# A change to a kernel

A Trainium2 kernel in raw Bass for eight cores. Each change is traced through the code before it is run; then its result is given, and at the end why.

## The inputs

From the reference program:

~~~python
D_MODEL = 2048
BATCH = 8
SEQ = 2048
DEPTH = 1
GRID_W = 64
Q_BLOCK = 128
A_HEADS = 8
A_HEAD_DIM = 64
A_V_DIM = 2 * A_HEAD_DIM
A_WIDTH = A_HEADS * A_V_DIM
B_HEADS = 8
B_KV_HEADS = 2
B_GROUP = B_HEADS // B_KV_HEADS
B_HEAD_DIM = 128
B_WIDTH = B_HEADS * B_HEAD_DIM
ROPE_SECTION = B_HEAD_DIM // 2
ROPE_THETA = 10000.0
N_BRANCHES = 2
IN_SIZES = (
    A_HEADS * 2 * A_HEAD_DIM,
    A_HEADS * 2 * A_HEAD_DIM,
    A_WIDTH,
    A_WIDTH,
    B_HEADS * B_HEAD_DIM,
    B_KV_HEADS * B_HEAD_DIM,
    B_KV_HEADS * B_HEAD_DIM,
    B_WIDTH,
    N_BRANCHES * D_MODEL,
)
IN_COLS = sum(IN_SIZES)
NORM_EPS = 1e-6
def setup_inputs(seed: int = 0) -> dict:
    key = jax.random.key(seed)
    ks = jax.random.split(key, 16)
    f32 = jnp.float32
    def gain(k, n):
        return (jnp.ones((DEPTH, n), f32) + 0.01 * jax.random.normal(k, (DEPTH, n), f32))
    return {
        "x": jax.random.normal(ks[0], (BATCH, SEQ, D_MODEL), f32),
        "norm_g": gain(ks[1], D_MODEL),
        "w_in": jax.random.normal(ks[2], (DEPTH, D_MODEL, IN_COLS), f32) * D_MODEL ** -0.5,
        "a_lambda_q1": 0.1 * jax.random.normal(ks[3], (DEPTH, A_HEAD_DIM), f32),
        "a_lambda_k1": 0.1 * jax.random.normal(ks[4], (DEPTH, A_HEAD_DIM), f32),
        "a_lambda_q2": 0.1 * jax.random.normal(ks[5], (DEPTH, A_HEAD_DIM), f32),
        "a_lambda_k2": 0.1 * jax.random.normal(ks[6], (DEPTH, A_HEAD_DIM), f32),
        "a_subln_g": gain(ks[7], A_V_DIM),
        "b_qnorm_g": gain(ks[8], B_HEAD_DIM),
        "b_knorm_g": gain(ks[9], B_HEAD_DIM),
        "w_proj_a": jax.random.normal(ks[10], (DEPTH, A_WIDTH, D_MODEL), f32) * A_WIDTH ** -0.5,
        "w_proj_b": jax.random.normal(ks[11], (DEPTH, B_WIDTH, D_MODEL), f32) * B_WIDTH ** -0.5,
        "w_out": jax.random.normal(ks[12], (DEPTH, D_MODEL, D_MODEL), f32) * D_MODEL ** -0.5,
        "final_g": jnp.ones((D_MODEL,), f32) + 0.01 * jax.random.normal(ks[13], (D_MODEL,), f32),
    }
~~~

## The kernel

This version passes the check below. Parts that the changes do not touch are left out, as marked.

~~~python
import math
from contextlib import ExitStack
import numpy as np
import concourse.bass as bass
import concourse.mybir as mybir
from concourse.bass_utils import run_bass_kernel_spmd
F32 = mybir.dt.float32
BF16 = mybir.dt.bfloat16
U8 = mybir.dt.uint8
AF = mybir.ActivationFunctionType
ALU = mybir.AluOpType
AX = mybir.AxisListType
S = 2048
D = 2048
KC = 16
NB = 16
BS = 512
INC = 10752
OFF_AV, OFF_BV = 2048, 5376
EPS = 1e-6
GRID_W = 64
NROW = BS // GRID_W
LAM_INIT = 0.8 - 0.6 * math.exp(0.0)
NW = 4
NX = 7
LEAD = 7
# ... lines 27 to 34 stand in the diff
class Counts:
    def __init__(self, sems, known):
        self.sems = sems
        self.total = {}
        self.value = {}
        self.known = known
    def up(self, name, key, by=1):
        self.total[name] = self.total.get(name, 0) + by
        self.value[(name, key)] = self.total[name]
        return self.sems[name], by
    def of(self, name, key):
        return self.sems[name], (self.known[(name, key)] if self.known else 1)
class Eng:
    def __init__(self, eng):
        self.eng = eng
        self.seen = {}
    def wait_ge(self, sem, value):
        if self.seen.get(id(sem), 0) < value:
            self.seen[id(sem)] = value
            self.eng.wait_ge(sem, value)
def fill_order():
    out = []
    for h in range(8):
        k, q = ("k", "q") if h < 7 else ("kB", "qB")
        n = h + 1 if h < 7 else 0
        prev = [("pv", 8 * (h - 1) + j) if h else None for j in (6, 7)]
        pv = [("pv", 8 * h + j) for j in range(6)]
        row = [("q", h, 3), prev[0], (k, n, 0), prev[1], ("g", h, 0), (k, n, 1), pv[0], (k, n, 2), pv[1],
                    ("g", h, 1), pv[2], (k, n, 3), pv[3], (q, n, 0), ("g", h, 2), pv[4], (q, n, 1), pv[5],
                    (q, n, 2), ("g", h, 3)]
        out.append([x for x in row if x != ("qB", 0, 2)])
    for h in range(8):
        J = 64 + 8 * h
        row = [("qB", h, 2), ("pv", J - 2), ("gB", h, 0), ("pv", J - 1), ("qB", h, 3), ("pv", J), ("gB", h, 1),
               ("pv", J + 1), ("qB", h + 1, 0), ("pv", J + 2), ("gB", h, 2), ("pv", J + 3), ("qB", h + 1, 1),
               ("pv", J + 4), ("gB", h, 3), ("pv", J + 5)]
        if h == 0:
            row[3], row[4] = row[4], row[3]
        if h in (1, 2):
            row.insert(3, ("kB", 1, 2 * h - 2))
# ... lines 75 to 101 stand in the diff
        return h * 16 + u // 4, u // 2 % 2, u % 2
    return 128 + h * 16 + u // 2, 0, u % 2
def last_row(T):
    return T * 4 + 3 if T < 128 else 512 + (T - 128) * 2 + 1
def stage0_order():
# ... lines 107 to 119 stand in the diff
    free = {4: 0.0, 5: 0.0, 6: 0.0}
    for n, x in enumerate(stage0_order()):
        b = 4 + n % 3
        bank[x], before[x], last[b] = b, last[b], x
    def take(x, until):
# ... lines 125 to 132 stand in the diff
            if kind == "r":
                take(("w", x), i + 3.2)
    return bank, before, last
BANK, BEFORE, BANK_LAST = place_banks()
SQ_BEFORE, RS_BEFORE, E_BEFORE, KP_BEFORE, KP_SLOT = {}, {}, {}, {}, {}
def chain_uses():
    sq = rs = e = None
    kp, n = {0: None, 1: None}, 0
    for i in range(NR):
        for x in DONE[i]:
            if x[0] == "pv" and x[1] < 64:
                SQ_BEFORE[("n", x[1])], sq = sq, ("n", x[1])
            elif x[0] in ("kB", "qB"):
                SQ_BEFORE[("r", x)], sq = sq, ("r", x)
                s, n = (n % 2, n + 1) if i >= 544 else (0, 0)
                KP_SLOT[x], KP_BEFORE[x], kp[s] = s, kp[s], x
                assert KP_BEFORE[x] is None or i - DONE_ROW[KP_BEFORE[x]] >= AUX_LAG + 2
            elif x[0] in ("g", "gB"):
                E_BEFORE[x], e = e, x
        for a in AUX[i]:
            RS_BEFORE[a], rs = rs, a
chain_uses()
def weight_order():
    out = [("k", 0), ("q", 0)]
    for h in range(8):
        out += [("k", h + 1), ("g", h), ("q", h + 1)] if h < 7 else [("kB", 0), ("g", 7), ("qB", 0)]
    for h in range(8):
        out += [("gB", h)] + ([("qB", h + 1)] if h < 7 else [])
    for half in range(2):
        for c in range(16):
            out += [(x, half, c) for x in ("ga", "gb", "yz")]
    return out
WORDER = weight_order()
WSLOT = {k: i % NW for i, k in enumerate(WORDER)}
N_RING = len([k for k in WORDER if k[0] not in ("ga", "gb", "yz")])
def program(nc, known):
    def din(name, shape):
        return nc.dram_tensor(name, list(shape), F32, kind="ExternalInput").ap()
    x_d = din("x", [S, D])
    win_d = din("w_in", [74, 128, KC * 128])
    wv_d = din("w_v", [2, 128, KC * 512])
    wvb_d = din("w_vb", [128, KC * 256])
    wp_d = din("w_proj", [16, 128, KC * 128])
    wout_d = din("w_out", [4, 128, KC * 512])
    pcol_d = din("pcol", [128, 3])
    lamv_d = din("lamv", [128, 256])
    ng_d = din("ngb", [128, D])
    fg_d = din("fgb", [128, D])
    cid_d = din("cident", [128, 512])
    qaug_d = din("qaug", [64, S])
# ... lines 183 to 189 stand in the diff
    up, of = C.up, C.of
    def sb(name, cols, dt=BF16):
        return nc.alloc_sbuf_tensor(name, [128, cols], dt).ap()
    U = [sb("u0", KC * 1024), sb("u1", KC * 1024)]
    U3 = [u.rearrange("p (k s) -> p k s", k=KC) for u in U]
    VR = sb("vr", 9 * 2048)
    VR4 = VR.rearrange("p (s n d) -> p s n d", s=9, n=NB)
    KXR = sb("kx", 4 * 2048)
    QXR = sb("qx", 2 * 2048)
    P2R = sb("p2", 2 * 2048)
    VB = sb("vb", 2 * 2048)
    VB4 = VB.rearrange("p (g n d) -> p g n d", g=2, n=NB)
    P1S = sb("p1", 3 * 2048 + 4 * BS)
    WR = sb("wr", NW * KC * 128)
    W4 = WR.rearrange("p (n k c) -> p n k c", n=NW, k=KC)
    TMP = sb("tmp", 9216, U8)
    WTR = sb("wt", 3 * KC * 256)
# ... lines 207 to 214 left out
    gains = {"qB": PCOL[:, 1:2], "kB": PCOL[:, 2:3]}
# ... lines 216 to 218 left out
    def asum(T, m, half):
        c = 16 + 4 * (T % 4) + 2 * m + half
        return SMALL[:, c:c + 1]
    KX = [[KXR[:, (2 * b + m) * 2048:(2 * b + m + 1) * 2048] for m in range(2)] for b in range(2)]
    QX = [QXR[:, m * 2048:(m + 1) * 2048] for m in range(2)]
# ... lines 224 to 226 left out
    WT = [WTR[:, i * 4096:(i + 1) * 4096].rearrange("p (k q) -> p k q", k=NB) for i in range(3)]
# ... lines 228 to 233 left out
    qT = QX[0]
    kT = [KX[0][0], VR[:, 8 * 2048:9 * 2048]]
    WKB1 = P2[0].rearrange("p (k c) -> p k c", k=KC)
    oag = [VR[:, h * 2048:(h + 1) * 2048] for h in range(8)]
    obg = [KX[0][1], KX[1][0], KX[1][1], QX[1], KX[0][0], VB[:, 0:2048], P2[0], P2[1]]
    xs = [WTR[:, i * 4096:(i + 1) * 4096].bitcast(F32) for i in range(2)]
    xb = P1[0:2]
# ... lines 241 to 243 left out
    WV = [[WR[:, 4096:8192], P1S[:, 4096:8192]], [KXR[:, 4096:8192], WTR[:, 8192:12288]]]
    WV = [[w.rearrange("p (k c) -> p k c", k=8) for w in ws] for ws in WV]
    WVB = TMP[:, 0:8192].bitcast(BF16).rearrange("p (k c) -> p k c", k=KC)
# ... lines 247 to 249 left out
    WO = [[P1[2], P1S[:, 6144:8192], QX[0], VB[:, 2048:4096]],
          [VR[:, i * 2048:(i + 1) * 2048] for i in range(4)],
          [VR[:, i * 2048:(i + 1) * 2048] for i in range(4, 8)],
          [KXR[:, i * 2048:(i + 1) * 2048] for i in range(4)]]
    WO = [[w.rearrange("p (k c) -> p k c", k=4) for w in ws] for ws in WO]
# ... lines 255 to 257 left out
    JK = VR[:, 8 * 2048:8 * 2048 + BS]
# ... lines 259 to 263 left out
    def u_tokens(kc, t0, n):
        return U3[t0 // 1024][:, kc, t0 % 1024:t0 % 1024 + n]
    def m_of(ts, kc):
        t0 = ts * 128 % 1024
        return (mT0[kc] if ts < 8 else U3[0][:, kc, :])[:, t0:t0 + 128]
    OUT = [(ts, ob) for ob in range(4) for ts in range(LEAD)] + [(ts, ob) for ts in range(LEAD, NB) for ob in range(4)]
    def tensor_program(eng):
        pe = Eng(eng)
        def wait_bank(x):
# ... lines 273 to 277 left out
            elif b[0] == "v1":
                pe.wait_ge(*of("vd", b))
            elif b[0] in ("k", "q"):
                pe.wait_ge(*of("kv", b))
            elif b[0] in ("g", "gB"):
                pe.wait_ge(*of("sg", b))
            elif b[0] in ("kB", "qB"):
                pe.wait_ge(*of("sq", b))
            elif b[0] in ("n", "r"):
# ... lines 287 to 305 stand in the diff
            nb = x[1]
            pe.wait_ge(*of("dt%d" % (nb % 2), ("x", nb)))
            for kc in range(KC):
# ... lines 309 to 342 stand in the diff
            h, t = T // 16, T % 16
# ... lines 344 to 350 stand in the diff
                ps = PS[2 * (i % 2) + ch % 2]
                q0, k0 = t * 128, ch * 512
                def qk(hi, c0, c1, **flags):
                    return eng.matmul(ps[:, c0:c1], lhsT=QX[m][0:hi, q0:q0 + 128], rhs=KX[h % 2][m][0:hi, k0 + c0:k0 + c1], **flags)
                if ch < t // 4:
                    r = qk(96, 0, 512, start=True, stop=True)
                elif ch > t // 4:
# ... lines 358 to 365 left out
        def scores_b(i):
            T, m, half = tile_of(i)
# ... lines 368 to 370 left out
            pe.wait_ge(*of("ro", ("kB", gk, 3)))
            pe.wait_ge(*of("ro", ("qB", h, t // 4)))
            for ch in (2 * half, 2 * half + 1):
# ... lines 374 to 376 left out
        def sums(kind, x):
            wait_bank((kind, x))
            if kind == "n":
                pe.wait_ge(*of("qd", x))
                eng.matmul(PS[BANK[("n", x)]][:, 0:256], lhsT=ones, rhs=SQ[:, 0:256], start=True, stop=True).then_inc(*up("nr", ("n", x)))
            else:
                pe.wait_ge(*of("sq", x))
                eng.matmul(PS[BANK[("r", x)]][:, :], lhsT=ones, rhs=SQ, start=True, stop=True)
                wait_bank(("w", x))
                pe.wait_ge(*of("kp", x))
                eng.matmul(PS[BANK[("w", x)]][:, :], lhsT=swapm, rhs=KP[KP_SLOT[x]], start=True, stop=True).then_inc(*up("nr", ("r", x)))
        for i in range(NR):
            if i < 512:
# ... lines 390 to 400 stand in the diff
            half, c, tb = n // 32, n // 2 % 16, n % 2
            j = (0 if n % 2 else 4) + (x == "gb")
            key = (x, half, c)
            if n >= 2:
                pe.wait_ge(*of("gt", (n - 2, x)))
            pe.wait_ge(*of("dw%d" % WSLOT[key], key))
            for kc in range(KC):
                r = eng.matmul(PS[j][:, :], lhsT=W4[:, WSLOT[key], kc, :], rhs=u_tokens(kc, half * 1024 + tb * BS, BS),
                               start=(kc == 0), stop=(kc == KC - 1))
            r.then_inc(*up("pj", (x, n)))
        def branch(n, x):
            half, c, tb = n // 32, n // 2 % 16, n % 2
            j = (0 if n % 2 else 4) + (2 if x == "y" else 3)
            key = ("yz", half, c)
            src, k0 = (oag, 0) if x == "y" else (obg, 8)
            t0 = half * 1024 + tb * BS
            if n >= 2:
                pe.wait_ge(*of("mm", (n - 2, x)))
            if x == "y":
                pe.wait_ge(*of("ep", 63))
            else:
                pe.wait_ge(*of("oc", 127))
            pe.wait_ge(*of("dw%d" % WSLOT[key], key))
            for kc in range(8):
                r = eng.matmul(PS[j][:, :], lhsT=W4[:, WSLOT[key], k0 + kc, :], rhs=src[kc][:, t0:t0 + BS],
                               start=(kc == 0), stop=(kc == 7))
            r.then_inc(*up("pj", (x, n)))
        for j in (4, 5, 6):
            b = BANK_LAST[j]
            if b[0] in ("g", "gB"):
                pe.wait_ge(*of("sg", b))
            elif b[0] in ("n", "r"):
                pe.wait_ge(*of("ln", b))
            elif b[0] == "w":
                pe.wait_ge(*of("sw", b[1]))
# ... lines 436 to 448 stand in the diff
                gate(n, "ga")
                gate(n, "gb")
            branch(n, "y")
            branch(n, "z")
        for g, (ts, ob) in enumerate(OUT):
            if g < 8:
                pe.wait_ge(*of("mg", 62 + g // 4))
                pe.wait_ge(*of("gt", (62 + g // 4, "gb")))
            else:
                pe.wait_ge(*of("ad", g - 8))
            pe.wait_ge(*of("dwo%d" % ob, 3 if ob == 0 else 0))
            if ts >= 8:
                pe.wait_ge(*of("mg", 63))
            for kc in range(KC):
                r = eng.matmul(PS[(g + 4) % 8][:, :], lhsT=m_of(ts, kc), rhs=WO[ob][kc // 4][:, kc % 4, :],
                               start=(kc == 0), stop=(kc == KC - 1))
            r.then_inc(*up("ot", g))
    def scalar_program(eng):
        act = Eng(eng)
        act.wait_ge(*of("sm", "prod"))
        eng.activation(out=ev, in_=prod, func=AF.Exp).then_inc(*up("nm", "ev"))
        def norm_x(nb):
            ss, ln, rr = (SSQ[:, k * NB + nb:k * NB + nb + 1] for k in range(3))
# ... lines 472 to 481 left out
        for nb in range(NB):
            if nb + 2 < NB:
                norm_x(nb + 2)
            act.wait_ge(*of("pj", ("v0", nb)))
            eng.activation(out=VR4[:, 1:5, nb, :], in_=PS[BANK[("v0", nb)]].rearrange("p (s d) -> p s d", s=4),
                           func=AF.Copy).then_inc(*up("ve", ("v0", nb)))
            act.wait_ge(*of("pj", ("vb", nb)))
            eng.activation(out=VB4[:, :, nb, :], in_=PS[BANK[("vb", nb)]][:, 0:256].rearrange("p (s d) -> p s d", s=2),
                           func=AF.Copy).then_inc(*up("ve", ("vb", nb)))
        def exp_row(i):
            T, m, half = tile_of(i)
            act.wait_ge(*of("sc", i))
            if T >= 128:
                dst, scale = P1[T % 3], 128.0 ** -0.5
            else:
                dst, scale = (P2[T % 2] if m else P1[T % 3]), 2.0 ** (-(T // 16 + 1))
            if m == 0 and half == 0 and T >= 3:
                act.wait_ge(*of("dt%d" % (T % 3), T - 3))
            if m == 0 and half == 0 and T < 3:
                act.wait_ge(*of("dt0", ("x", 14)))
                act.wait_ge(*of("dt1", ("x", 15)))
            if m == 1 and half == 0 and T >= 2:
                act.wait_ge(*of("wn", T - 2))
            eng.activation(out=dst[:, half * 1024:(half + 1) * 1024], in_=pair(i), func=AF.Exp, scale=float(scale),
                           accum_out=asum(T, m, half)).then_inc(*up("ex", i))
        def silu_exp(x):
            act.wait_ge(*of("pj", x))
            if E_BEFORE[x] is not None:
                act.wait_ge(*of("sg", E_BEFORE[x]))
# ... lines 511 to 515 left out
        def square(x):
            act.wait_ge(*of("pj", x))
            act.wait_ge(*of("kp", x))
# ... lines 519 to 521 left out
        def rsqrt_of(a):
# ... lines 523 to 525 left out
            if b is not None and b[0] == "n":
                act.wait_ge(*of("ep", b[1]))
            elif b is not None:
                act.wait_ge(*of("ro", b[1]))
# ... lines 530 to 532 left out
        def after(i):
# ... lines 534 to 538 left out
            for a in AUX[i]:
                rsqrt_of(a)
        for i in range(NR):
# ... lines 542 to 544 left out
        after(NR - 1)
        for n in range(64):
            j = 0 if n % 2 else 4
            if n >= 2:
                act.wait_ge(*of("mg", n - 2))
            else:
                act.wait_ge(*of("oc", 127))
            act.wait_ge(*of("pj", ("ga", n)))
            eng.activation(out=sa[n % 2], in_=PS[j][:, :], func=AF.Sigmoid).then_inc(*up("gt", (n, "ga")))
            act.wait_ge(*of("pj", ("gb", n)))
            eng.activation(out=sbt[n % 2], in_=PS[j + 1][:, :], func=AF.Sigmoid).then_inc(*up("gt", (n, "gb")))
        for g, (ts, ob) in enumerate(OUT):
            act.wait_ge(*of("ad", g))
# ... lines 558 to 561 left out
            if ts >= 8 and ob == 0:
                act.wait_ge(*of("fn", ("rr", ts - 8)))
            eng.activation(out=JK, in_=t[:, ob * BS:(ob + 1) * BS], func=AF.Square, accum_out=ss4[:, ob:ob + 1]).then_inc(*up("fn", g))
            if ob == 3:
                ss, ln, rr = (SSQ[:, 32 + 3 * (ts % 8) + k:33 + 3 * (ts % 8) + k] for k in range(3))
                if ts >= 8:
                    act.wait_ge(*of("rd", ts - 8))
# ... lines 569 to 574 left out
    def vector_program(eng):
        dve = Eng(eng)
        dve.wait_ge(*of("dc0", 0))
        dve.wait_ge(*of("dc1", 0))
        eng.tensor_tensor(out=LPROD, in0=LAMV[:, 0:128], in1=LAMV[:, 128:256], op=ALU.mult).then_inc(*up("sm", "lprod"))
        dve.wait_ge(*of("sm", "lprod"))
        eng.reduce_sum(out=prod, in_=LPROD.rearrange("p (a b) -> p a b", a=2), axis=AX.X).then_inc(*up("sm", "prod"))
        dve.wait_ge(*of("nm", "ev"))
        eng.tensor_tensor(out=lam, in0=SMALL[:, 2:3], in1=SMALL[:, 3:4], op=ALU.subtract).then_inc(*up("sm", "lam"))
        dve.wait_ge(*of("sm", "lam"))
        eng.tensor_scalar(out=neglam, in0=lam, scalar1=LAM_INIT, scalar2=-1.0, op0=ALU.add, op1=ALU.mult).then_inc(*up("sm", "neglam"))
        eng.tensor_scalar(out=sub08, in0=sub_col, scalar1=1.0 - LAM_INIT, scalar2=None, op0=ALU.mult).then_inc(*up("sm", "sub08"))
        def scale_x(nb):
            dve.wait_ge(*of("dng", 0))
# ... lines 589 to 592 left out
            eng.scalar_tensor_tensor(out=xb[nb % 2], in0=xs[nb % 2], scalar=SSQ[:, 2 * NB + nb:2 * NB + nb + 1], in1=NG,
                                     op0=ALU.mult, op1=ALU.mult).then_inc(*up("xb", nb))
        def values_out(nb):
            dve.wait_ge(*of("pj", ("v1", nb)))
            eng.tensor_copy(out=VR4[:, 5:9, nb, :],
                            in_=PS[BANK[("v1", nb)]].rearrange("p (s d) -> p s d", s=4)).then_inc(*up("vd", ("v1", nb)))
        def keys_out(x):
            _, h, tb = x
            dve.wait_ge(*of("pj", x))
            if h >= 2:
                dve.wait_ge(*of("sc", 64 * (h - 1) - 1))
            for m in range(2):
                r = eng.tensor_copy(out=KX[h % 2][m][0:64, tb * BS:(tb + 1) * BS], in_=PS[BANK[x]][64 * m:64 * m + 64, :])
            r.then_inc(*up("kv", x))
        def queries_out(x):
            _, h, tb = x
            dve.wait_ge(*of("pj", x))
            if h:
                dve.wait_ge(*of("sc", last_row((h - 1) * 16 + 4 * tb + 3)))
            for m in range(2):
                r = eng.tensor_scalar(out=QX[m][0:64, tb * BS:(tb + 1) * BS], in0=PS[BANK[x]][64 * m:64 * m + 64, :],
                                      scalar1=float(2.0 ** (h - 2)), scalar2=None, op0=ALU.mult)
            r.then_inc(*up("kv", x))
        scale_x(0)
        scale_x(1)
# ... lines 618 to 630 stand in the diff
            i = last_row(T)
            a0 = 16 + 4 * (T % 4)
            s4 = SMALL[:, a0:a0 + 4].rearrange("p (m c) -> p m c", m=2)
            dve.wait_ge(*of("ex", i))
            eng.tensor_tensor(out=SUMS, in0=s4[:, :, 0], in1=s4[:, :, 1], op=ALU.add).then_inc(*up("ns", (T, 0)))
            dve.wait_ge(*of("ns", (T, 0)))
            eng.reciprocal(out=RCP, in_=SUMS).then_inc(*up("ns", (T, 1)))
            dve.wait_ge(*of("ns", (T, 1)))
            eng.tensor_scalar(out=P2[T % 2], in0=P2[T % 2], scalar1=RCP[:, 1:2], scalar2=neglam, op0=ALU.mult,
                              op1=ALU.mult).then_inc(*up("ns", (T, 2)))
            eng.tensor_scalar(out=P1[T % 3], in0=P1[T % 3], scalar1=RCP[:, 0:1], scalar2=None, op0=ALU.mult).then_inc(*up("ns", (T, 3)))
            dve.wait_ge(*of("ns", (T, 3)))
            eng.tensor_tensor(out=P1[T % 3], in0=P1[T % 3], in1=P2[T % 2], op=ALU.add).then_inc(*up("wn", T))
        def normalise_b(T):
# ... lines 645 to 647 left out
            eng.tensor_tensor(out=SUMS[:, 0:1], in0=SMALL[:, a0:a0 + 1], in1=SMALL[:, a0 + 1:a0 + 2], op=ALU.add).then_inc(*up("ns", (T, 0)))
            dve.wait_ge(*of("ns", (T, 0)))
            eng.reciprocal(out=RCP[:, 0:1], in_=SUMS[:, 0:1]).then_inc(*up("ns", (T, 1)))
            dve.wait_ge(*of("ns", (T, 1)))
            eng.tensor_scalar(out=P1[T % 3], in0=P1[T % 3], scalar1=RCP[:, 0:1], scalar2=None, op0=ALU.mult).then_inc(*up("wn", T))
        def output_a(J):
            b = SQ_BEFORE[("n", J)]
            dve.wait_ge(*of("pv", J))
            if J:
                dve.wait_ge(*of("ep", J - 1))
            eng.tensor_copy(out=OT, in_=PS[7][:, 0:256]).then_inc(*up("oc", J))
            dve.wait_ge(*of("oc", J))
            if b is not None:
                dve.wait_ge(*of("nr", b))
            eng.tensor_tensor(out=SQ[:, 0:256], in0=OT, in1=OT, op=ALU.mult).then_inc(*up("qd", J))
        def output_a2(J):
            h, j = J // 8, J % 8
            dve.wait_ge(*of("rs", ("n", J)))
            dve.wait_ge(*of("sg", ("g", h, j // 2)))
            dve.wait_ge(*of("oc", J))
            eng.tensor_tensor(out=OT, in0=OT, in1=RS[:, 0:256], op=ALU.mult).then_inc(*up("rp", ("A", J)))
            dve.wait_ge(*of("rp", ("A", J)))
            eng.scalar_tensor_tensor(out=oag[h][:, j * 256:(j + 1) * 256], in0=OT, scalar=sub08,
                                     in1=SG[j // 2][:, j % 2 * 256:j % 2 * 256 + 256], op0=ALU.mult,
                                     op1=ALU.mult).then_inc(*up("ep", J))
        def output_b(J):
            h, j = (J - 64) // 8, J % 8
            dve.wait_ge(*of("pv", J))
            dve.wait_ge(*of("sg", ("gB", h, j // 2)))
            eng.tensor_tensor(out=obg[h][:, j * 256:(j + 1) * 256], in0=PS[7][:, 0:256],
                              in1=SG[j // 2][:, j % 2 * 256:j % 2 * 256 + 256], op=ALU.mult).then_inc(*up("oc", J))
        def silu_end(x):
            dve.wait_ge(*of("em", x))
            eng.tensor_tensor(out=SG[x[2]], in0=PS[BANK[x]][:, :], in1=EM, op=ALU.mult).then_inc(*up("sg", x))
        def gain_times(x):
            dve.wait_ge(*of("pj", x))
            if KP_BEFORE[x] is not None:
                dve.wait_ge(*of("nr", ("r", KP_BEFORE[x])))
            eng.tensor_scalar(out=KP[KP_SLOT[x]], in0=PS[BANK[x]][:, :], scalar1=gains[x[0]], scalar2=None, op0=ALU.mult).then_inc(*up("kp", x))
        def rope(x):
            kind, h, tb = x
            dst = kT[h] if kind == "kB" else qT
            ps = PS[BANK[("w", x)]]
            r0 = tb * NROW
            dve.wait_ge(*of("drope", 0))
            dve.wait_ge(*of("nr", ("r", x)))
            dve.wait_ge(*of("kp", x))
            for half in range(2):
                p_ = slice(64 * half, 64 * half + 64)
                if half == 0:
                    ct = rope3[0:64, 0, r0:r0 + NROW].unsqueeze(2).to_broadcast([64, NROW, 64])
                    st = rope3[0:64, 1, r0:r0 + NROW].unsqueeze(2).to_broadcast([64, NROW, 64])
# ... lines 700 to 702 left out
                eng.tensor_tensor(out=ps[p_, :].rearrange("p (a b) -> p a b", b=64),
                                  in0=ps[p_, :].rearrange("p (a b) -> p a b", b=64), in1=st,
                                  op=ALU.mult).then_inc(*up("rp", (x, 1 + 2 * half)))
                eng.tensor_tensor(out=RA[p_, :].rearrange("p (a b) -> p a b", b=64),
                                  in0=KP[KP_SLOT[x]][p_, :].rearrange("p (a b) -> p a b", b=64), in1=ct,
                                  op=ALU.mult).then_inc(*up("rp", (x, 2 + 2 * half)))
            dve.wait_ge(*of("rp", (x, 4)))
            eng.tensor_tensor(out=RA, in0=RA, in1=ps, op=ALU.add).then_inc(*up("sw", x))
            dve.wait_ge(*of("sw", x))
# ... lines 712 to 716 left out
            eng.tensor_tensor(out=dst[:, tb * BS:(tb + 1) * BS], in0=RA, in1=RS, op=ALU.mult).then_inc(*up("ro", x))
        def first_after(i):
            for x in DONE[i]:
                if x[0] == "k":
                    keys_out(x)
                elif x[0] == "q":
                    queries_out(x)
                elif x[0] in ("kB", "qB"):
                    gain_times(x)
                elif x[0] == "pv" and x[1] < 64:
                    output_a(x[1])
                elif x[0] == "pv":
                    output_b(x[1])
        def then_after(i):
            for x in DONE[i]:
                if x[0] in ("g", "gB"):
                    silu_end(x)
            for kind, x in AUX[i]:
                if kind == "n":
# ... lines 736 to 738 left out
        for i in range(NR):
# ... lines 740 to 743 left out
            T = tile_of(i)[0]
# ... lines 745 to 749 left out
        then_after(NR - 2)
        first_after(NR - 1)
        then_after(NR - 1)
        output_b(126)
        output_b(127)
        for n in range(64):
            half, c, tb = n // 32, n // 2 % 16, n % 2
            j = 0 if n % 2 else 4
            dve.wait_ge(*of("gt", (n, "ga")))
            dve.wait_ge(*of("pj", ("y", n)))
            eng.tensor_tensor(out=sa[n % 2], in0=PS[j + 2][:, :], in1=sa[n % 2], op=ALU.mult).then_inc(*up("mm", (n, "y")))
            dve.wait_ge(*of("gt", (n, "gb")))
            dve.wait_ge(*of("pj", ("z", n)))
            eng.tensor_tensor(out=sbt[n % 2], in0=PS[j + 3][:, :], in1=sbt[n % 2], op=ALU.mult).then_inc(*up("mm", (n, "z")))
            dve.wait_ge(*of("mm", (n, "z")))
            dst = (mT0[c] if half == 0 else U3[0][:, c, :])[:, tb * BS:(tb + 1) * BS]
            eng.tensor_tensor(out=dst, in0=sa[n % 2], in1=sbt[n % 2], op=ALU.add).then_inc(*up("mg", n))
        def finish_tile(ts):
            t = xh[ts % NX]
            rr = SSQ[:, 34 + 3 * (ts % 8):35 + 3 * (ts % 8)]
            dve.wait_ge(*of("dfg", 0))
            dve.wait_ge(*of("fn", ("rr", ts)))
            for half in range(2):
                c_ = slice(half * 1024, half * 1024 + 1024)
                r = eng.scalar_tensor_tensor(out=t[:, c_], in0=t[:, c_], scalar=rr, in1=FG[:, c_], op0=ALU.mult, op1=ALU.mult)
                r.then_inc(*up("rd", (ts, 0) if half == 0 else ts))
        for g, (ts, ob) in enumerate(OUT):
# ... lines 777 to 779 left out
            eng.tensor_tensor(out=t[:, ob * BS:(ob + 1) * BS], in0=PS[(g + 4) % 8][:, :], in1=t[:, ob * BS:(ob + 1) * BS],
                              op=ALU.add).then_inc(*up("ad", g))
            if g >= 2 and OUT[g - 2][1] == 3:
                finish_tile(OUT[g - 2][0])
        finish_tile(NB - 1)
    def gpsimd_program(eng):
        pool = Eng(eng)
        def ring(i):
            key = WORDER[i]
            slot = i % NW
            if i in (2, 3):
                pool.wait_ge(*of("pj", ("v0", NB - 1)))
            if i >= NW:
                b = WORDER[i - NW]
                if b[0] in ("ga", "gb", "yz"):
                    pool.wait_ge(*of("pj", ("z" if b[0] == "yz" else b[0], 32 * b[1] + 2 * b[2] + 1)))
                else:
                    pool.wait_ge(*of("pj", (b[0], b[1], 3)))
            if key[0] == "yz":
                src = wp_d[key[2]]
            elif key[0] in ("ga", "gb"):
                src = win_d[CHUNK[key[0]] + key[2]]
# ... lines 802 to 837 stand in the diff
        eng.dma_start(out=LAMV, in_=lamv_d[:, :]).then_inc(*up("dc1", 0, 16))
        eng.dma_start(out=xs[0], in_=x_d[0:128, :]).then_inc(*up("dx0", 0, 16))
        eng.dma_start(out=NG, in_=ng_d[:, :]).then_inc(*up("dng", 0, 16))
        eng.dma_start(out=xs[1], in_=x_d[128:256, :]).then_inc(*up("dx1", 1, 16))
        for nb in range(NB):
            sp.wait_ge(*of("xb", nb))
            eng.dma_start_transpose(out=U3[nb // 8][:, :, nb % 8 * 128:(nb % 8 + 1) * 128],
                                    in_=xb[nb % 2]).then_inc(*up("dt%d" % (nb % 2), ("x", nb), 16))
            if nb + 2 < NB:
                eng.dma_start(out=xs[nb % 2], in_=x_d[(nb + 2) * 128:(nb + 3) * 128, :]).then_inc(*up("dx%d" % (nb % 2), nb + 2, 16))
        sp.wait_ge(*of("sm", "prod"))
        eng.dma_start(out=ROPE, in_=crope_d[:, :]).then_inc(*up("drope", 0, 16))
        for T in range(256):
            J = T // 2
            if J >= 3:
                sp.wait_ge(*of("pv", J - 3))
# ... lines 854 to 875 stand in the diff
            rows_ = slice(ts * 128, (ts + 1) * 128)
            if ts == NB - 1:
                sp.wait_ge(*of("rd", (ts, 0)))
                eng.dma_start(out=out_d[rows_, 0:1024], in_=xh[ts % NX][:, 0:1024]).then_inc(*up("do%d" % (ts % NX), (ts, 0), 16))
                sp.wait_ge(*of("rd", ts))
                eng.dma_start(out=out_d[rows_, 1024:2048], in_=xh[ts % NX][:, 1024:2048]).then_inc(*up("dlast", 0, 16))
                continue
            sp.wait_ge(*of("rd", ts))
            eng.dma_start(out=out_d[rows_, :], in_=xh[ts % NX]).then_inc(*up("do%d" % (ts % NX), ts, 16))
            if ts + NX < NB:
                sp.wait_ge(*of("do%d" % (ts % NX), ts))
                x_tile(ts + NX)
        for ts in range(NB - NX, NB - 1):
            sp.wait_ge(*of("do%d" % (ts % NX), ts))
        sp.wait_ge(*of("do%d" % ((NB - 1) % NX), (NB - 1, 0)))
        sp.wait_ge(*of("dlast", 0))
# ... lines 892 to 899 left out
def build_nc(s):
    assert s == S
# ... lines 902 to 905 left out
def make_consts(S):
# ... lines 907 to 920 left out
    rows = np.arange(32, dtype=np.float32)
    cols = np.arange(64, dtype=np.float32)
    ang_r = (rows[None, :] * invd[:, None]).astype(np.float32)
# ... lines 924 to 930 left out
    hi = (256 * (t // 256)).astype(np.float32)
    lo = (t % 256).astype(np.float32)
    one = np.ones(S, np.float32)
    qaug = np.zeros((64, S), np.float32)
    qaug[0:4] = [one, one, -hi, -lo]
    qaug[32:36] = -2.0 * qaug[0:4]
    kaug = np.zeros((64, S), np.float32)
    kaug[0:4] = [hi, lo, one, one]
    kaug[32:36] = kaug[0:4]
    return cident, crope.reshape(128, 256), qaug, kaug
def make_in_maps(x, norm_g, w_in, a_lambda_q1, a_lambda_k1, a_lambda_q2, a_lambda_k2, a_subln_g, b_qnorm_g,
# ... lines 942 to 950 left out
    w = f(w_in).reshape(KC, 128, INC)
    keep = np.concatenate([np.arange(0, OFF_AV), np.arange(OFF_AV + 1024, OFF_BV), np.arange(OFF_BV + 256, INC)])
    order = np.concatenate([keep[0:2048], keep[2048:3072], keep[3072:]])
    wc = w[:, :, order].reshape(KC, 128, 74, 128).transpose(2, 1, 0, 3).reshape(74, 128, KC * 128)
# ... lines 955 to 971 left out
def kernel(x, norm_g, w_in, a_lambda_q1, a_lambda_k1, a_lambda_q2, a_lambda_k2, a_subln_g, b_qnorm_g,
           b_knorm_g, w_proj_a, w_proj_b, w_out, final_g):
    x = np.asarray(x)
    B, S, _ = x.shape
# ... lines 976 to 983 left out
~~~

## The check

Each version is built for the chip and then run in the instruction-level simulator with its race detector on. The run must end, and the outputs must be finite and agree with the reference within bounds. A version can fail by a data race, a semaphore race, a deadlock, NaN or inf, wrong values, a read of memory that it has not written, or a refusal by the build. The simulator fills memory that was never written with NaN and refuses most reads of bytes that still belong to an earlier tile.

## Change 1, to the kernel above

~~~diff
--- before.py
+++ after.py
@@ -27,8 +27,8 @@
 CHUNK = {"q": 0, "k": 8, "g": 16, "qB": 24, "kB": 32, "gB": 34, "ga": 42, "gb": 58}
 SEMS = ("pj", "sc", "pv", "nr", "ot",
         "nm", "ve", "ex", "em", "sq", "ln", "rs", "gt", "fn",
-        "sm", "xb", "vd", "kv", "ns", "wn", "sg", "oc", "qd", "ep", "kp", "rp", "sw", "ro", "mm", "mg", "ad", "rd",
-        "dc0", "dc1", "dng", "drope", "dcid", "dv0", "dv1", "dvb", "daug", "dk1", "dwx", "dwc", "dfg", "dlast",
+        "sm", "xb", "vd", "kv", "ns", "wn", "sg", "oc", "qd", "ep", "kp", "rp", "sw", "ro", "mm", "mg", "ad", "rd", "mz",
+        "dc0", "dc1", "dng", "drope", "dcid", "dv0", "dv1", "dvb", "daug", "dk1", "dwx", "dfg", "dlast",
         "dt0", "dt1", "dt2") \
     + tuple(f"dw{i}" for i in range(NW)) + tuple(f"dx{i}" for i in range(NX)) + tuple(f"do{i}" for i in range(NX)) \
     + tuple(f"dwo{i}" for i in range(4))
@@ -75,27 +75,54 @@
             row.insert(8, ("kB", 1, 2 * h - 1))
         out.append([x for x in row if x[0] != "qB" or x[1] < 8])
     return [[x for x in row if x] for row in out]
+T_EXP, T_MM = 1.22, 0.2157
+T_ACT = {"g": 1.86, "gB": 1.86, "kB": 0.6, "qB": 0.6, "n": 0.8, "r": 1.25}
+AUX_LAG = 3
+def width(x):
+    return 0.5 if x[0] == "pv" else 1.0
 def rows_of_program():
     rows, parts = [], []
-    for hh, order in enumerate(fill_order()):
-        units = 64 if hh < 8 else 32
-        steps = [(x, p) for x in order for p in range(2 if x[0] == "pv" else 4)]
+    done, aux = [[] for _ in range(768 + 12)], [[] for _ in range(768 + 12)]
+    order = fill_order()
+    for hh, head in enumerate(order):
+        branch, h = ("A", hh) if hh < 8 else ("B", hh - 8)
+        units = 64 if branch == "A" else 32
+        steps = [(x, k) for x in head for k in range(16)]
+        total_act = units * T_EXP + sum(T_ACT.get(x[0], T_ACT["n"] if x[0] == "pv" and x[1] < 64 else 0.0)
+                                        + (T_ACT["r"] if x[0] in ("kB", "qB") else 0.0) for x in head)
+        total_pe = units * 2 * T_MM + sum(width(x) * T_MM for x, k in steps)
+        quarters = [(n, k) for n, x in enumerate(head) for k in ((8, 16) if x[0] == "pv" else (4, 8, 12, 16))]
+        act = pe = 0.0
+        at = 0
         for u in range(units):
-            rows.append(("A" if hh < 8 else "B", hh % 8, u))
-            parts.append(steps[u * len(steps) // units:(u + 1) * len(steps) // units])
-    return rows, parts
-ROWS, PARTS = rows_of_program()
+            i = len(rows)
+            rows.append((branch, h, u))
+            act += T_EXP + sum(T_ACT.get(x[0], 0.0) for x in (done[i - 1] if i else []))
+            act += sum(T_ACT[a[0]] for a in (aux[i - 1] if i else []))
+            pe += 2 * T_MM
+            mine = []
+            goal = (u + 1) * len(quarters) // units
+            while at < len(steps) and (at < 16 * quarters[goal - 1][0] + quarters[goal - 1][1] if goal and hh >= 7 else
+                                       hh < 7 and (u == units - 1 or pe + T_MM / 2 < total_pe * act / total_act)):
+                x, k = steps[at]
+                pe += width(x) * T_MM
+                at += 1
+                if mine and mine[-1][0] == x:
+                    mine[-1] = (x, mine[-1][1], k + 1)
+                else:
+                    mine.append((x, k, k + 1))
+                if k == 15:
+                    done[i].append(x)
+                    if x[0] == "pv" and x[1] < 64:
+                        aux[i + AUX_LAG].append(("n", x[1]))
+                    elif x[0] in ("kB", "qB"):
+                        aux[i + AUX_LAG].append(("r", x))
+            assert at == len(steps) or u < units - 1
+            parts.append(mine)
+    return rows, parts, done, aux
+ROWS, PARTS, DONE, AUX = rows_of_program()
 NR = len(ROWS)
-AUX_LAG = 3
-DONE = [[x for x, p in parts if p == (1 if x[0] == "pv" else 3)] for parts in PARTS] + [[] for _ in range(12)]
 DONE_ROW = {x: i for i, names in enumerate(DONE) for x in names}
-AUX = [[] for _ in range(NR + 12)]
-for _i, _names in enumerate(DONE):
-    for _x in _names:
-        if _x[0] == "pv" and _x[1] < 64:
-            AUX[_i + AUX_LAG].append(("n", _x[1]))
-        elif _x[0] in ("kB", "qB"):
-            AUX[_i + AUX_LAG].append(("r", _x))
 def tile_of(i):
     br, h, u = ROWS[i]
     if br == "A":
@@ -107,13 +134,13 @@
     out = []
     for nb in range(NB):
         out += [("v0", nb), ("vb", nb)]
-        if nb % 4 == 3:
-            out.append(("k", 0, nb // 4))
-            if nb < 15:
-                out.append(("q", 0, nb // 4))
-        if nb >= 6:
-            out.append(("v1", nb - 6))
-    return out + [("v1", nb) for nb in range(10, 16)]
+        if nb >= 4:
+            out.append(("v1", nb - 4))
+        if nb in (7, 9, 11, 15):
+            out.append(("k", 0, (7, 9, 11, 15).index(nb)))
+        if nb in (8, 10, 12):
+            out.append(("q", 0, (8, 10, 12).index(nb)))
+    return out + [("v1", nb) for nb in range(12, 16)]
 def place_banks():
     bank, before = {}, {}
     last = {4: None, 5: None, 6: None}
@@ -125,8 +152,8 @@
         b = min(free, key=lambda j: (free[j], j))
         bank[x], before[x], last[b], free[b] = b, last[b], x, until
     for i in range(NR):
-        for x, p in PARTS[i]:
-            if x[0] != "pv" and p == 0:
+        for x, lo, hi in PARTS[i]:
+            if x[0] != "pv" and lo == 0:
                 take(x, DONE_ROW[x] + (3.0 if x[0][0] == "g" else 2.0))
         for kind, x in AUX[i]:
             take((kind, x), i + 1.7)
@@ -183,7 +210,6 @@
     kaug_d = din("kaug", [64, S])
     crope_d = din("crope", [128, 256])
     out_d = nc.dram_tensor("out", [S, D], F32, kind="ExternalOutput").ap()
-    wob_d = nc.dram_tensor("w_out_bf", [4, 128, KC * 512], BF16, kind="Internal").ap()
     stack = ExitStack()
     sems = {n: stack.enter_context(nc.semaphore("s_" + n)) for n in SEMS}
     C = Counts(sems, known)
@@ -287,19 +313,19 @@
                 pe.wait_ge(*of("ln", b))
             else:
                 pe.wait_ge(*of("sw", b[1]))
-        def project(x, part):
+        def project(x, lo, hi):
             key = (x[0], x[1])
-            if part == 0:
+            if lo == 0:
                 wait_bank(x)
                 if key == ("kB", 1):
                     pe.wait_ge(*of("dwx", 0))
                 else:
                     pe.wait_ge(*of("dw%d" % WSLOT[key], key))
             w = WKB1 if key == ("kB", 1) else W4[:, WSLOT[key]]
-            for kc in range(4 * part, 4 * part + 4):
+            for kc in range(lo, hi):
                 r = eng.matmul(PS[BANK[x]][:, :], lhsT=w[:, kc, :], rhs=u_tokens(kc, x[2] * BS, BS),
                                start=(kc == 0), stop=(kc == KC - 1))
-            if part == 3:
+            if hi == KC:
                 r.then_inc(*up("pj", x))
         def values(x, w, n):
             wait_bank(x)
@@ -309,34 +335,33 @@
                 r = eng.matmul(PS[BANK[x]][:, 0:n], lhsT=u_tokens(kc, nb * 128, 128), rhs=w(kc),
                                start=(kc == 0), stop=(kc == KC - 1))
             r.then_inc(*up("pj", x))
-        def weights_by_values(J, part):
-            if part == 0:
+        def weights_by_values(J, lo, hi):
+            if lo == 0:
                 pe.wait_ge(*of("dt%d" % (2 * J % 3), 2 * J))
                 pe.wait_ge(*of("dt%d" % ((2 * J + 1) % 3), 2 * J + 1))
                 if J:
                     pe.wait_ge(*of("oc", J - 1))
-            for kb in range(8 * part, 8 * part + 8):
+            for kb in range(lo, hi):
                 v = VR4[:, J // 8 + 1, kb, :] if J < 64 else VB4[:, (J - 64) // 32, kb, :]
                 r = eng.matmul(PS[7][:, 0:256], lhsT=v, rhs=WT[J % 3][:, kb, :], start=(kb == 0), stop=(kb == NB - 1))
-            if part == 1:
+            if hi == NB:
                 r.then_inc(*up("pv", J))
         for x in stage0_order():
             if x[0] == "v0":
-                pe.wait_ge(*of("dv0", 1))
+                pe.wait_ge(*of("dv0", 3))
                 values(x, lambda kc: WV[0][kc // 8][:, kc % 8, :], 512)
             elif x[0] == "vb":
                 pe.wait_ge(*of("dvb", 0))
                 values(x, lambda kc: WVB[:, kc, :], 256)
             elif x[0] == "v1":
-                pe.wait_ge(*of("dv1", 1))
+                pe.wait_ge(*of("dv1", 3))
                 values(x, lambda kc: WV[1][kc // 8][:, kc % 8, :], 512)
             else:
                 pe.wait_ge(*of("dt0", ("x", 4 * x[2] + 2)))
                 pe.wait_ge(*of("dt1", ("x", 4 * x[2] + 3)))
-                for part in range(4):
-                    project(x, part)
+                project(x, 0, KC)
         pe.wait_ge(*of("nm", (NB - 1, 0)))
-        pe.wait_ge(*of("daug", 0))
+        pe.wait_ge(*of("daug", (("k", 1), 32)))
         pe.wait_ge(*of("dcid", 0))
         def scores_a(i):
             T, m, half = tile_of(i)
@@ -344,7 +369,7 @@
             if i >= 2:
                 pe.wait_ge(*of("ex", i - 2))
             if h:
-                pe.wait_ge(*of("dk1", 0))
+                pe.wait_ge(*of("dk1", (1, 32)))
             pe.wait_ge(*of("kv", ("k", h, 3)))
             pe.wait_ge(*of("kv", ("q", h, t // 4)))
             for ch in (2 * half, 2 * half + 1):
@@ -390,11 +415,11 @@
                 scores_a(i)
             else:
                 scores_b(i)
-            for x, part in PARTS[i]:
+            for x, lo, hi in PARTS[i]:
                 if x[0] == "pv":
-                    weights_by_values(x[1], part)
+                    weights_by_values(x[1], lo, hi)
                 else:
-                    project(x, part)
+                    project(x, lo, hi)
             for kind, x in AUX[i]:
                 sums(kind, x)
         def gate(n, x):
@@ -436,13 +461,11 @@
             else:
                 pe.wait_ge(*of("sq", b))
         gate(0, "ga")
-        weights_by_values(126, 0)
-        weights_by_values(126, 1)
+        weights_by_values(126, 0, NB)
         gate(0, "gb")
         pe.wait_ge(*of("ex", NR - 1))
         gate(1, "ga")
-        weights_by_values(127, 0)
-        weights_by_values(127, 1)
+        weights_by_values(127, 0, NB)
         gate(1, "gb")
         for n in range(64):
             if n >= 2:
@@ -618,13 +641,13 @@
         for nb in range(NB):
             if nb + 2 < NB:
                 scale_x(nb + 2)
-            if nb % 4 == 3:
-                keys_out(("k", 0, nb // 4))
-                if nb < 15:
-                    queries_out(("q", 0, nb // 4))
-            if nb >= 6:
-                values_out(nb - 6)
-        for nb in range(10, 16):
+            if nb >= 4:
+                values_out(nb - 4)
+            if nb in (7, 9, 11, 15):
+                keys_out(("k", 0, (7, 9, 11, 15).index(nb)))
+            if nb in (8, 10, 12):
+                queries_out(("q", 0, (8, 10, 12).index(nb)))
+        for nb in range(12, 16):
             values_out(nb)
         dve.wait_ge(*of("sm", "sub08"))
         def normalise_a(T):
@@ -802,36 +825,51 @@
             else:
                 src = win_d[CHUNK[key[0]] + key[1]]
             eng.dma_start(out=WR[:, slot * 2048:(slot + 1) * 2048], in_=src).then_inc(*up("dw%d" % slot, key, 16))
-        for half in range(2):
-            eng.dma_start(out=WV[0][half], in_=wv_d[0][:, half * 4096:(half + 1) * 4096].rearrange(
-                "p (k c) -> p k c", k=8)).then_inc(*up("dv0", half, 16))
-        pool.wait_ge(*of("xb", 0))
+        def values_weights(hf, q):
+            src = wv_d[hf][:, q * 2048:(q + 1) * 2048].rearrange("p (k c) -> p k c", k=4)
+            eng.dma_start(out=WV[hf][q // 2][:, q % 2 * 4:q % 2 * 4 + 4, :], in_=src).then_inc(*up("dv%d" % hf, q, 16))
+        def positions(dst, src, sem, key):
+            for r0 in (0, 32):
+                eng.dma_start(out=dst[64 + r0:68 + r0, :], in_=src[r0:r0 + 4, :]).then_inc(*up(sem, (key, r0), 16))
+        for q in range(4):
+            values_weights(0, q)
         eng.dma_start(out=TMP[:, 0:8192].bitcast(BF16), in_=wvb_d[:, :]).then_inc(*up("dvb", 0, 16))
-        pool.wait_ge(*of("xb", 2))
+        for q in range(4):
+            pool.wait_ge(*of("xb", q))
+            values_weights(1, q)
+        pool.wait_ge(*of("xb", 4))
         ring(0)
+        pool.wait_ge(*of("xb", 5))
         ring(1)
-        pool.wait_ge(*of("xb", 5))
-        for half in range(2):
-            eng.dma_start(out=WV[1][half], in_=wv_d[1][:, half * 4096:(half + 1) * 4096].rearrange(
-                "p (k c) -> p k c", k=8)).then_inc(*up("dv1", half, 16))
-        pool.wait_ge(*of("xb", 10))
         eng.dma_start(out=CID, in_=cid_d[:, :]).then_inc(*up("dcid", 0, 16))
         for m in range(2):
-            eng.dma_start(out=QX[m][64:128, :], in_=qaug_d[:, :]).then_inc(*up("daug", ("q", m), 16))
-            eng.dma_start(out=KX[0][m][64:128, :], in_=kaug_d[:, :]).then_inc(*up("daug", 0, 16))
+            eng.memset(QX[m][64:128, :], 0.0).then_inc(*up("mz", ("q", m)))
+            eng.memset(KX[0][m][64:128, :], 0.0).then_inc(*up("mz", ("k", m)))
+        pool.wait_ge(*of("mz", ("k", 1)))
+        for m in range(2):
+            positions(QX[m], qaug_d, "daug", ("q", m))
+            positions(KX[0][m], kaug_d, "daug", ("k", m))
         ring(2)
         ring(3)
         pool.wait_ge(*of("pj", ("v1", NB - 1)))
         for m in range(2):
-            eng.dma_start(out=KX[1][m][64:128, :], in_=kaug_d[:, :]).then_inc(*up("dk1", 0, 16))
+            eng.memset(KX[1][m][64:128, :], 0.0).then_inc(*up("mz", ("k1", m)))
+        pool.wait_ge(*of("mz", ("k1", 1)))
+        for m in range(2):
+            positions(KX[1][m], kaug_d, "dk1", m)
         for i in range(4, len(WORDER)):
             ring(i)
-            if i < 20:
-                ob, c_ = (i - 4) // 4, slice((i - 4) % 4 * 2048, ((i - 4) % 4 + 1) * 2048)
-                eng.dma_start(out=wob_d[ob][:, c_], in_=wout_d[ob][:, c_]).then_inc(*up("dwc", ob if i % 4 == 3 else (ob, i), 16))
             if WORDER[i] == ("gB", 0):
                 pool.wait_ge(*of("wn", 127))
                 eng.dma_start(out=P2[0], in_=win_d[CHUNK["kB"] + 1]).then_inc(*up("dwx", 0, 16))
+            if WORDER[i] == ("yz", 1, 3):
+                for q in range(4):
+                    eng.dma_start(out=WO[0][q], in_=wout_d[0][:, q * 2048:(q + 1) * 2048].rearrange(
+                        "p (k c) -> p k c", k=4)).then_inc(*up("dwo0", q, 16))
+        pool.wait_ge(*of("pj", ("z", 63)))
+        eng.dma_start(out=VR[:, 0:8192], in_=wout_d[1]).then_inc(*up("dwo1", 0, 16))
+        eng.dma_start(out=VR[:, 8192:16384], in_=wout_d[2]).then_inc(*up("dwo2", 0, 16))
+        eng.dma_start(out=KXR, in_=wout_d[3]).then_inc(*up("dwo3", 0, 16))
     def sync_program(eng):
         sp = Eng(eng)
         eng.dma_start(out=PCOL[:, :], in_=pcol_d[:, :]).then_inc(*up("dc0", 0, 16))
@@ -854,22 +892,14 @@
             sp.wait_ge(*of("wn", T))
             eng.dma_start_transpose(out=WT[J % 3][:, :, T % 2 * 128:T % 2 * 128 + 128],
                                     in_=P1[T % 3]).then_inc(*up("dt%d" % (T % 3), T, 16))
-        sp.wait_ge(*of("oc", 127))
-        for ob in range(4):
-            sp.wait_ge(*of("dwc", ob))
-        for q in range(4):
-            eng.dma_start(out=WO[0][q], in_=wob_d[0][:, q * 2048:(q + 1) * 2048].rearrange("p (k c) -> p k c", k=4)).then_inc(*up("dwo0", q, 16))
         def x_tile(ts):
             eng.dma_start(out=xh[ts % NX], in_=x_d[ts * 128:(ts + 1) * 128, :]).then_inc(*up("dx%d" % (ts % NX), ("E", ts), 16))
         sp.wait_ge(*of("pj", ("gb", 63)))
         for ts in range(4):
             x_tile(ts)
         sp.wait_ge(*of("pj", ("z", 63)))
-        eng.dma_start(out=VR[:, 0:8192], in_=wob_d[1]).then_inc(*up("dwo1", 0, 16))
         for ts in range(4, NX):
             x_tile(ts)
-        eng.dma_start(out=VR[:, 8192:16384], in_=wob_d[2]).then_inc(*up("dwo2", 0, 16))
-        eng.dma_start(out=KXR, in_=wob_d[3]).then_inc(*up("dwo3", 0, 16))
         sp.wait_ge(*of("mg", 63))
         eng.dma_start(out=FG, in_=fg_d[:, :]).then_inc(*up("dfg", 0, 16))
         for ts in range(NB):
~~~

### Trace

1. Hunks in order.
- SEMS gains "mz", drops "dwc".
- `rows_of_program` paces heads 0–6 by modelled time in steps of one k block, and returns PARTS (x, lo, hi), DONE, AUX.
- `stage0_order` and the Vector loop reorder v1, k, q (banks 4–6).
- `place_banks`, `project`, `weights_by_values` take lo, hi.
- `wob_d` is dropped.
- Waits become dv0/dv1 key 3, daug `(("k", 1), 32)`, dk1 `(1, 32)`.
- Pool loads value weights in quarters, the TMP load loses its xb 0 wait, position rows become a memset plus four-row DMAs (QX, KX), and WO loads move from SP to Pool.

2. Do the new keys exist? `values_weights` raises dv0 and dv1 by 16 for q = 0..3, so key 3 is 64, reachable only when all four have landed. `positions` raises by (key, r0): daug has eight DMAs and its last key, `(("k", 1), 32)`, is 128; dk1 has four, and (1, 32) is 64. Each value is the semaphore's total, so no subset meets it. dwo0 key 3 is 64; dwo1..3 keep key 0. No printed use of dwc or wob_d remains.

3. Quarter shapes. Quarter q covers source columns 2048q to 2048q+2047, seen as 4 x 512. The target is `WV[hf][q // 2][:, q % 2 * 4:q % 2 * 4 + 4, :]`, also 4 x 512; q = 3 fills k 12–15. The fp32-to-bf16 cast is issued from Pool, where the Trainium skill puts casting DMAs.

4. Position rows. make_consts fills rows 0–3 and 32–35 of qaug and kaug, all others zero. The memset clears partitions 64–127 and the DMAs write 64–67 and 96–99: the same contents. Could a DMA overtake a memset? `pool.wait_ge(*of("mz", ("k", 1)))` is 4, after four increments; the second pair waits for 6. PE then waits on daug or dk1, so partitions 68–95 are ordered through the memset, mz, the DMA and daug. GpSimd memset into SBUF is legal.

5. Do the memsets hit a live tenant? KX[1] is KXR 4096:8192, which is WV[1][0]; Pool waits for pj ("v1", 15) first. QX and KX[0] are cleared after xb 5 instead of xb 10. keys_out and queries_out write partitions 0–63 only. The old program let queries_out and keys_out write these tiles from nb = 3, so they held no scratch used to the end of stage 0. ring(2), ring(3) keep their wait on pj ("v0", 15), covering WV[0][0] in WR.

6. TMP load without xb 0. WVB occupies TMP bytes 0–8191. The old wait also followed the lambda products on Vector. Whether LAMV or LPROD lies in TMP is in left-out lines. The ROPE load waits for "prod", consistent with a tenant there instead, but this does not decide it. No printed line shows an early TMP user.

7. Stage 0. PE at nb = 4 issues v0, vb, v1 0; at 7 v1 3, k0; at 8 v1 4, q0; at 15 v1 11, k3; then v1 12–15. Vector runs values_out before keys_out or queries_out at the same nb, matching. Does Pool block? dv1's last quarter needs xb 3, which Vector makes at nb = 1, before its first values_out at nb = 4. ring(0) and ring(1) need xb 4 and 5, made at nb = 2 and 3. k tb = 1 at nb 9 needs transposes 6 and 7; tb = 3 at nb 15 needs 14 and 15. No cycle.

8. Pacing, heads 0–6. Could pv J be placed before its tiles' rows? pv j of a head needs rows through unit 8j + 7. Middle head: 256 step widths plus 128 for scores, total 384; Scalar work 78.1 + 7.4 + 6.4 = 91.9. Steps grow about 3.1 a row, plus about 8 after each g and 3 after each n. pv0 starts after 80 widths, near unit 20, need 7; pv3 after 152, near 38, need 31; pv5 after 216, near 55, need 47. Head 0: pv0 near 19, pv2 near 33 against 23. Every margin is several rows.

9. Could pv be too late? The transpose for T waits pv J-3, and exp T+3 waits that transpose, so pv j must come before about unit 8j + 38. pv5 at 55 against 78; pv6 near 71 against 86. q2 of the next head starts near 57, and its copy waits for unit 47. The last row takes the remaining steps, about 8 for g3, so every head ends complete.

10. Heads 7–15. quarters has two entries for pv and four otherwise, goal is the old slice end, and `16 * quarters[goal-1][0] + quarters[goal-1][1]` is the same boundary. goal 0 yields False. DONE is therefore unchanged there, and the KP assertion sees the old distances. lo == 0 and hi == 16 mark the same start and end. In heads 0–6 a projection spans about five rows and holds its bank two or three more, with n for 1.7, which fits three banks; each reuse still waits through BEFORE. Successive pv ends lie at least 24 steps apart, over AUX_LAG of 3 even after a burst, so SQ reuse does not stall on a later row.

11. WO loads. At ("yz", 1, 3) the ring waits for pj ("gb", 37), from four entries earlier. PE issued that after branch z of 35, and branch z waits `oc` 127. So the former gate is implied: P1[2], P1S 6144:8192, QX[0] and VB's second half are past their last attention reads. The VR and KXR loads follow pj ("z", 63), as before; JK starts at VR 16384, outside them. Output matmuls wait on dwo*, and Pool's remaining rings depend only on gates and branches, so no cycle forms.

12. Weighing. No certain fault appears. The riskiest new access is the zeroed position rows read by scores, closed by the wait on mz 4 and then daug 128. The remaining doubt is the early TMP load, whose neighbours are unprinted. The forecast is a pass.

Verdict before the run: it passes the check (chance of passing: 81 in 100).

### Result

The version passed the check. It also gave the right result on a Trainium2 chip.

## Why change 1 passed

A near version deadlocked:

~~~text
DeadlockException: Deadlock detected!
simulate(): machine quiescent with 5 timeline(s) still parked — deadlock:
  Core 0: PE waits for ACT, ACT waits for SP, SP waits for PE.
  Core 0: PE is stuck at I-4857 (EventSemaphore, just before kernel.py:390): s_ex (Sem107) is 404 and must be >= 405. ACT I-15462 (Activation, kernel.py:539) would add 1, but comes 1 instruction after I-15461, where ACT is stuck; 363 more instructions would add to it.
[cut]
~~~

From that version to this one:

~~~diff
--- before.py
+++ after.py
@@ -85,50 +85,39 @@
     done, aux = [[] for _ in range(768 + 12)], [[] for _ in range(768 + 12)]
     order = fill_order()
-    roped = -9
-    for branch, heads in (("A", order[:8]), ("B", order[8:])):
+    for hh, head in enumerate(order):
+        branch, h = ("A", hh) if hh < 8 else ("B", hh - 8)
         units = 64 if branch == "A" else 32
-        steps = [(x, k) for head in heads for x in head for k in range(16)]
-        total_act = 8 * units * T_EXP
-        for head in heads:
-            for x in head:
-                total_act += T_ACT.get(x[0], T_ACT["n"] if x[0] == "pv" and x[1] < 64 else 0.0)
-                total_act += T_ACT["r"] if x[0] in ("kB", "qB") else 0.0
-        total_pe = 8 * units * 2 * T_MM + sum(width(x) * T_MM for x, k in steps)
-        for pending in done[len(rows) - 1:len(rows)] + aux[max(len(rows) - 1, 0):len(rows) + 12] if rows else []:
-            total_act += sum(T_ACT.get(x[0], 0.0) for x in pending)
-        ratio = total_pe / total_act
+        steps = [(x, k) for x in head for k in range(16)]
+        total_act = units * T_EXP + sum(T_ACT.get(x[0], T_ACT["n"] if x[0] == "pv" and x[1] < 64 else 0.0)
+                                        + (T_ACT["r"] if x[0] in ("kB", "qB") else 0.0) for x in head)
+        total_pe = units * 2 * T_MM + sum(width(x) * T_MM for x, k in steps)
+        quarters = [(n, k) for n, x in enumerate(head) for k in ((8, 16) if x[0] == "pv" else (4, 8, 12, 16))]
         act = pe = 0.0
         at = 0
-        for h in range(8):
-            for u in range(units):
-                i = len(rows)
-                rows.append((branch, h, u))
-                act += T_EXP
-                for x in done[i - 1] if i else []:
-                    act += T_ACT.get(x[0], 0.0)
-                for a in aux[i - 1] if i else []:
-                    act += T_ACT[a[0]]
-                pe += 2 * T_MM
-                mine = []
-                last = h == 7 and u == units - 1
-                while at < len(steps) and (last or pe + T_MM / 2 < ratio * act):
-                    x, k = steps[at]
-                    if k == 15 and x[0] in ("kB", "qB"):
-                        if i - roped < (AUX_LAG + 2 if i < 560 else 3):
-                            break
-                        roped = i
-                    pe += width(x) * T_MM
-                    at += 1
-                    if mine and mine[-1][0] == x:
-                        mine[-1] = (x, mine[-1][1], k + 1)
-                    else:
-                        mine.append((x, k, k + 1))
-                    if k == 15:
-                        done[i].append(x)
-                        if x[0] == "pv" and x[1] < 64:
-                            aux[i + AUX_LAG].append(("n", x[1]))
-                        elif x[0] in ("kB", "qB"):
-                            aux[i + AUX_LAG].append(("r", x))
-                parts.append(mine)
+        for u in range(units):
+            i = len(rows)
+            rows.append((branch, h, u))
+            act += T_EXP + sum(T_ACT.get(x[0], 0.0) for x in (done[i - 1] if i else []))
+            act += sum(T_ACT[a[0]] for a in (aux[i - 1] if i else []))
+            pe += 2 * T_MM
+            mine = []
+            goal = (u + 1) * len(quarters) // units
+            while at < len(steps) and (at < 16 * quarters[goal - 1][0] + quarters[goal - 1][1] if goal and hh >= 7 else
+                                       hh < 7 and (u == units - 1 or pe + T_MM / 2 < total_pe * act / total_act)):
+                x, k = steps[at]
+                pe += width(x) * T_MM
+                at += 1
+                if mine and mine[-1][0] == x:
+                    mine[-1] = (x, mine[-1][1], k + 1)
+                else:
+                    mine.append((x, k, k + 1))
+                if k == 15:
+                    done[i].append(x)
+                    if x[0] == "pv" and x[1] < 64:
+                        aux[i + AUX_LAG].append(("n", x[1]))
+                    elif x[0] in ("kB", "qB"):
+                        aux[i + AUX_LAG].append(("r", x))
+            assert at == len(steps) or u < units - 1
+            parts.append(mine)
     return rows, parts, done, aux
 ROWS, PARTS, DONE, AUX = rows_of_program()
~~~

The pass depends on `rows_of_program` placing each `pv` early enough. `exp_row` of tile T waits for transpose T-3. In the SP loop the transpose for T waits for `("pv", J - 3)`. The scores of row i wait for `ex` of i-2. So, while tile 2J+9 is below 128 (four rows a tile), `pv` J must be issued before row 8J+38.

The near version hung at that bound. PE needed `s_ex` at 405, the exp of row 404, to go on with row 406. Row 404 opens tile 101, which waits for transpose 98 (J = 49), which waits for `pv` 46: 8·46+38 = 406. The printed part of the message names a semaphore for PE only, so `pv` 46 is read from the waits. Rows 400 to 403 are done, so transpose 97 has landed, and the only wait on PE that the SP loop has before transpose 98 is `pv` 46.

There `ratio` was taken over eight heads. By the model constants it is 3040 widths over 744.9, or 4.08. Heads 1 to 6 need 384 over 91.9, or 4.18; the average is lower because head 7 carries kB and qB work (368 over 103.0, or 3.57). Heads 0 to 5 then fall about 44 widths behind, and `pv` 46, 24 widths into head 6, misses row 405 (hand estimate, not run).

The passing version computes `total_act` and `total_pe` per head and ends each of heads 0 to 6 with `u == units - 1`, so no lag crosses a head; by the same kind of estimate `pv` 46 ends near unit 5 of head 6, and it must be issued before unit 22. The rule comes from the code's waits.

The trace in hindsight. The forecast was right. Step 9 decided it: "pv j must come before about unit 8j + 38", with "pv6 near 71 against 86", is the bound the near version hit. One detail there is false for most heads: "about 8 for g3". Only head 0 lacks a carried g3 charge (1.86 of 90.3, 7.6 widths); in heads 1 to 6 the preceding g3 is charged at the first row, leaving about 3 widths for the last. The unit estimates of steps 8 and 9 for heads 1 to 6 leave out the same carried charge and so lie two or three rows late: pv5 starts near 52 rather than 55, and pv6 ends near 69 rather than 71. The margins in both directions remain, so the conclusions stand. Step 6 rested on left-out lines; the clean run settles, for the simulator, that dropping the `xb` 0 wait before the TMP load races with nothing. The chip run gave right values.

To carry over. When filler matmuls are re-paced between rows of a software pipeline, derive from the waits the last row at which each result may be issued, then check the pacing model head by head, since a rate averaged over unequal heads can accumulate lag until that row is missed.
